# A change to a kernel

A Trainium2 kernel in raw Bass. Each change is traced through the code before it is run; then its result is given, and at the end why.

## The inputs

From the reference program:

~~~python
D_MODEL = 1024
BATCH = 1
SEQ = 256
DEPTH = 1
GRID_W = 64
CTX_LEN = 256
HEAD_DIM = 64
GLA_WIDTH = D_MODEL // 4
RWKV_WIDTH = D_MODEL // 4
SSD_WIDTH = D_MODEL - GLA_WIDTH - RWKV_WIDTH
GLA_HEADS = GLA_WIDTH // HEAD_DIM
GLA_DV = HEAD_DIM
GLA_DK = HEAD_DIM // 2
GLA_KEY_WIDTH = GLA_HEADS * GLA_DK
GLA_GATE_RANK = 16
GLA_GATE_TAU = 16.0
GLA_CHUNK = 16
RWKV_HEADS = RWKV_WIDTH // HEAD_DIM
RWKV_N = HEAD_DIM
RWKV_DECAY_RANK = 32
RWKV_A_RANK = 32
RWKV_GATE_RANK = 64
RWKV_DECAY_SCALE = 0.606531
RWKV_LN_EPS = 64e-5
SSD_HEADS = SSD_WIDTH // HEAD_DIM
SSD_P = HEAD_DIM
SSD_N = 128
SSD_GROUPS = 2
SSD_CONV = 4
SSD_CHUNK = 64
N_EXPERTS = 32
TOP_K = 4
D_FF = D_MODEL
SWIGLU_LIMIT = 7.0
SWIGLU_ALPHA = 1.702
NORM_EPS = 1e-6
GLA_COLS = 2 * GLA_KEY_WIDTH + 2 * GLA_WIDTH + 2 * GLA_GATE_RANK
RWKV_COLS = 3 * RWKV_WIDTH + 2 * RWKV_DECAY_RANK + RWKV_A_RANK + RWKV_GATE_RANK
SSD_XBC = SSD_WIDTH + 2 * SSD_GROUPS * SSD_N
IN_COLS = GLA_COLS + RWKV_COLS + SSD_COLS
~~~

The reference program's inputs, by name, type and shape:

~~~text
x: float32 [1, 256, 1024]
c: float32 [1, 1024]
ctx: float32 [1, 256, 1024]
c_ctx: float32 [1024]
w_ada: float32 [1, 1024, 6144]
b_ada: float32 [1, 6144]
norm1_g: float32 [1, 1024]
norm2_g: float32 [1, 1024]
w_in: float32 [1, 1024, 3280]
gla_gate_w: float32 [1, 2, 16, 128]
gla_gate_b: float32 [1, 2, 128]
gla_norm_g: float32 [1, 4, 64]
rw_mu: float32 [1, 2, 928]
rw_w0: float32 [1, 2, 256]
rw_w2: float32 [1, 2, 32, 256]
rw_a0: float32 [1, 256]
rw_a2: float32 [1, 32, 256]
rw_g2: float32 [1, 64, 256]
rw_kk: float32 [1, 256]
rw_ka: float32 [1, 256]
rw_rk: float32 [1, 4, 64]
rw_lnx_g: float32 [1, 4, 64]
rw_lnx_b: float32 [1, 4, 64]
ssd_conv_w: float32 [1, 4, 1024]
ssd_conv_b: float32 [1, 1024]
ssd_dt_bias: float32 [1, 2, 8]
ssd_a_log: float32 [1, 2, 8]
ssd_d: float32 [1, 8]
ssd_norm_g: float32 [1, 512]
w_out: float32 [1, 1024, 1024]
router_w: float32 [1, 1024, 32]
router_b: float32 [1, 32]
moe_w_gu: float32 [1, 32, 1024, 2048]
moe_b_gu: float32 [1, 32, 2048]
moe_w_down: float32 [1, 32, 1024, 1024]
moe_b_down: float32 [1, 32, 1024]
final_norm_g: float32 [1024]
~~~

## The kernel

This version passes the check below. Parts that the changes do not touch are left out, as marked.

~~~python
from contextlib import ExitStack
import concourse.bass as bass
import numpy as np
from concourse import mybir
from concourse.alu_op_type import AluOpType as ALU
F32 = mybir.dt.float32
I32 = mybir.dt.int32
ACT = mybir.ActivationFunctionType
P = 128
D, L, NT = 1024, 256, 512
KD = D // P
GRID_W = 64
DECAY = 0.606531
E, TOPK, FF, SLOTS = 32, 4, 1024, 64
LOWEST = -3.0e38
EXTRA = L * TOPK // SLOTS
WORDS = 53152
RING = 8
# ... lines 19 to 33 left out
def constants():
    u, t = np.arange(P)[:, None], np.arange(P)[None, :]
    same = u // 64 == t // 64
# ... lines 37 to 46 left out
    last[:, 65] = (np.arange(P) // E + 1) * SLOTS
# ... lines 48 to 58 left out
        self.full, self.free, self.at = full, free, {}
# ... lines 60 to 68 left out
        g, _, before, _ = self.at[name]
# ... lines 70 to 79 left out
        g, _, before, _ = self.at[name]
        eng.wait_ge(self.free[g], before + parts)
    def emptied(self, eng, name):
        g, _, _, after = self.at[name]
# ... lines 84 to 108 left out
    at = {}
# ... lines 110 to 121 left out
DOUBLINGS = 6
# ... lines 123 to 141 left out
def rwkv_round_table():
    t = []
    def both(name, bank, parts=1):
# ... lines 145 to 147 left out
    def prepare(s, part):
        if part == 0:
            both(f"cu{s}", upper)
        if part == 1:
            both(f"ab{s}", lower)
        if part == 2:
            both(f"ak{s}", lower)
        if part == 3:
            both(f"bk{s}", lower)
            both(f"at{s}", upper)
        if part == 4:
            both(f"bv{s}", lower)
    def conclude(s, part):
        if part == 0:
            both(f"qg{s}", lower)
        if part == 1:
            both(f"mt{s}", lower)
        if part == 2:
            both(f"nv{s}", lower)
        if part == 3 and s > 0:
            both(f"rs{2 * s}", lower)
        if part == 4 and s < 3:
            both(f"rs{2 * s + 1}", lower)
        if part == 5 and s >= 2:
            both(f"ol{s}", lower)
    for part in range(4):
        prepare(0, part)
    for s in range(4):
# ... lines 176 to 180 left out
        if s:
            for part in range(5):
                conclude(s - 1, part)
# ... lines 184 to 189 left out
    for part in (0, 1, 2, 3, 5):
        conclude(3, part)
    t.append(("ro", 0, 1))
    return t
def hybrid_block(nc, a):
    with ExitStack() as ctx:
        sem = lambda name: ctx.enter_context(nc.semaphore(name))
        arena = ctx.enter_context(nc.sbuf_tensor("arena", [P, WORDS], F32))
        ints = ctx.enter_context(nc.sbuf_tensor("ints", [P, 2 * EXTRA + 8], I32))
        PS = ctx.enter_context(nc.psum_tensor("PS", [P, 8, 512], F32))
# ... lines 200 to 291 left out
        PLAIN, TURNED, SERIES = 0, 1, 2
# ... lines 293 to 311 left out
        over = lambda first, n: Area(first.offset, first.offset + n)
# ... lines 313 to 328 left out
        hg = mb_.take(2, KD, 2 * SLOTS)
        h2k, bgrow = ma.take(2, D), ma.take(FF)
        bdn, m5r, fgr = bgrow, hg[:, 1].rearrange("p k t -> p (k t)"), held[1][:, 0:D]
        this_e = ma.take(SLOTS)
# ... lines 333 to 339 left out
        after = lambda first, n: Area(first.offset, first.offset + n)
        masks = Area(C_TXB * P, C_IOTA * P)
        m5h, glu, lin, sgm = (masks.take(512) for _ in range(4))
        biases = after(w0b, 768)
        act_, selw = biases.take(512), biases.take(2, 2, SLOTS)
        factors = after(W2A, 1024)
        ye, actT = factors.take(512), factors.take(4, 2, SLOTS)
        rows = after(csil, 768)
        SW, sel = rows.take(2, L), rows.take(2, 2 * SLOTS)
        gT = after(rtw, 256).take(L)
        small_masks = after(C[:, C_SMALL, :], 256)
        rt1, rt2 = small_masks.take(2, E), small_masks.take(2, E)
        left = small_masks.take(2, E + 4)
        BD = slice(64, 64 + E)
        rtwA = lin[:, 0:KD * E].rearrange("p (k e) -> p k e", k=KD)
        r2 = small[:, 46:48]
        partial = glu[:, 0:L]
        msk3 = act_[:, 0:192].rearrange("p (a b) -> p a b", a=2)
        by_half = small[:, 53:57]
        ring_start = first_blocks + [slots[0], slots[2], slots[4]] + [xT.rearrange("p k t -> p (k t)"), after_cat]
        ring = [arena[:, ap.offset:ap.offset + 4096] for ap in ring_start] + held
        result = ring[0][:, 0:2 * D].rearrange("p (a b) -> p a b", a=2)
        full = [sem(f"pair_full{g}") for g in range(5)]
        free = [sem(f"pair_free{g}") for g in range(5)]
        R = Rounds(round_table(), full, free)
        bank_full = [sem(f"bank_full{g}") for g in range(8)]
        bank_free = [sem(f"bank_free{g}") for g in range(8)]
        Q = Rounds(rwkv_round_table(), bank_full, bank_free)
        named = lambda names: [sem(n) for n in names.split()]
        ident_in = sem("ident_in")
        consts_in, params_in, x_in, mats_in, xT_in = named("consts_in params_in x_in mats_in xT_in")
        late_in, hg_part = sem("late_in"), sem("hg_part")
        zeroed = sem("zeroed")
        slot_full = {s: sem(f"slot_full{s}") for s in (0, 1, 2, 3, 4, 5, 12, 13)}
        ring_full = [sem(f"ring_full{r}") for r in range(RING + 2)]
        ring_free = [sem(f"ring_free{r}") for r in range(RING + 2)]
        slot_free = {s: sem(f"slot_free{s}") for s in (0, 1, 2, 3, 4, 5, 12, 13)}
        vec_step, act_step, moe_vec = named("vec_step act_step moe_vec")
        pool_step, kk_norm, shift_init = named("pool_step kk_norm shift_init")
        silu_c, squares1, var1, root_ready, diag_ready, mod_ready = named("silu_c squares1 var1 root_ready diag_ready mod_ready")
        conv_init, conv_silu = named("conv_init conv_silu")
        h_by_vec, h_by_act = named("h_by_vec h_by_act")
        dt_abs, dt_exp, dt_ready, ctx_w, xw_ready = named("dt_abs dt_exp dt_ready ctx_w xw_ready")
        E_ready, w_ready, ssq_ready, sn_std = named("E_ready w_ready ssq_ready sn_std")
        gz_abs, gz_exp, g_ready, gkw_ready, qi_exp, qi_ready = named("gz_abs gz_exp g_ready gkw_ready qi_exp qi_ready")
        lv_arg, lv_exp, lk_ready, level_half, gsq_ready, gn_std, gla_done = named("lv_arg lv_exp lk_ready level_half gsq_ready gn_std gla_done")
        rw_tanh, rz_sig, lw_ready, kk_sq, rw_pre, gate_sig = named(
            "rw_tanh rz_sig lw_ready kk_sq rw_pre gate_sig")
        rw_in, squares_ready, cat_ready, ssd_done = named("rw_in squares_ready cat_ready ssd_done")
        block_parts, out_parts = named("block_parts out_parts")
        first_out, half_by_token, sums_ready = named("first_out half_by_token sums_ready")
        hats_ready, diag_set, series_set = named("hats_ready diag_set series_set")
        rows_ready, = named("rows_ready")
        rt_max, rt_exp, mask_ready, gates_ready, onehot_ready = named("rt_max rt_exp mask_ready gates_ready onehot_ready")
        sel_ready, selw_ready, gathered, hg_ready, glu_ready, sig_ready, act_ready = named(
# ... lines 395 to 401 stand in the diff
                return PS[:, 7, 0:min(n, 512)]
            return PS[:, 2 * g:2 * g + 2, :].rearrange("p a b -> p (a b)")[:, 0:n]
        def bank_of(name):
            return PS[:, 2 * R.group(name) + 1, :]
        def o_of(h):
            return h % 2 * 2 + h // 2
        def bank(name, n=512):
            return PS[:, Q.group(name), 0:n]
        def kept(j):
            return slice(PLAIN, SERIES + 1) if j < DOUBLINGS - 2 else slice(PLAIN, SERIES + 1, 2) if j == DOUBLINGS - 2 else slice(SERIES, SERIES + 1)
        def doubled(name, u, j):
            return PS[:, Q.group(name) + u, 0:384].rearrange("p (m x t) -> p m x t", m=2, x=3)[:, :, kept(j), :]
        def banks(name, n):
            b = Q.group(name)
            return PS[:, b:b + 2, 0:n].rearrange("p b (c y) -> p b c y", c=2)
        def small_mask(i, *shape):
            m = C[:, C_SMALL:C_SMALL + 3, :].rearrange("p a b -> p (a b)")[:, 64 * i:64 * i + 64]
            for _ in shape:
                m = m.unsqueeze(1)
            return m.to_broadcast([P, *shape, 64])
        def tile_of(s, d):
            return TILE_ORDER[d][s]
        def tile_cols(s, d):
            return slice(tile_of(s, d) * P, tile_of(s, d) * P + P)
        def lat_cols(s, d):
            return slice((tile_of(s, d) - 2) * P, (tile_of(s, d) - 1) * P)
        def state(d, i):
            return Nv[d][:, d, :, :] if i == 1 else Sh[d][:, i - 2, :, :]
        def chunk_of(i, d):
            return i % 2 if d == 0 else 1 - i % 2
        def Cb(i, n=1):
            return C[:, i:i + n, :].rearrange("p a b -> p (a b)")
        loads = [(s, 2, "ada", 2 * m) for m, s in enumerate((0, 2, 4, 12))]
        def streamed(kind, n):
            return (2 * ((n + 1) % 2), 2, "in", n) if kind == "in" else (4 + n % 2, 1, "ada", n)
        used, n_ada = [], 8
        for g, names in enumerate(W_GROUPS):
            for name in names:
                for j in range(len(PROJ[name])):
                    if name == names[-1] and j == len(PROJ[name]) - 1:
                        used.append(("in", g))
                    for _ in range(ADA_LOAD_AFTER.get((name, j), 0)):
                        used.append(("ada", n_ada))
                        n_ada += 1
        loads += [streamed(kind, n) for kind, n in (("in", 0), ("ada", 8), ("in", 1), ("ada", 9))]
        loads += [streamed(kind, n + 2) for kind, n in used if n + 2 < (len(W_GROUPS) if kind == "in" else 24)]
        loads += [(2 + n, 1, "out", n) for n in range(4)]
        base = [0] * 14
        holder = [None] * 14
        place, before = {}, {}
        for s, width, kind, n in loads:
            before[kind, n] = sorted({h for h in holder[s:s + width] if h})
            base[s] += 1
# ... lines 455 to 467 left out
        def ring_at(m, i, s, past=False):
            q = PER * i + s
            r, used = q % RING, q // RING
            here = isinstance(m, int) and m == AHEAD
            if here and q in (4, 5):
                return RING + q - 4, 0
            if r in (4, 5) and (here or past):
                used -= 1
            return r, m * 3 + used
# ... lines 477 to 480 left out
        def _(sp):
# ... lines 482 to 484 left out
            def load_ada(n):
                s = place["ada", n][0]
                slot_wait("ada", n)
                if n < 8:
                    first = arena[:, slots[s].offset:slots[s].offset + 4096]
                    sp.dma_start(first, a["ada_first"][n // 2].rearrange("p k c -> p (k c)")).then_inc(slot_full[s], 16)
# ... lines 491 to 509 left out
            def load_slot(r, e, s):
                src = gu_k[bass.ds(e, 1), s, :, :] if s < 4 else dn_k[bass.ds(e, 1), s - 4, :, :]
                sp.dma_start(ring[r], src.rearrange("a p c -> p (a c)")).then_inc(ring_full[r], 16)
            def load_part(r, e, s, x):
                at = slice(512 * x, 512 * x + 512)
                src = gu_k[bass.ds(e, 1), s, :, :].rearrange("a p c -> p (a c)")[:, at]
                sp.dma_start(ring[r][:, at], src).then_inc(ring_full[r] if x == 7 else block_parts, 16)
# ... lines 517 to 544 left out
            for x in range(2):
                sp.dma_start(bgrow[32 * x:32 * x + E, :], a["moe_b_gu"][0, :, FF * x:FF * x + FF]).then_inc(late_in, 16)
# ... lines 547 to 555 left out
            for q in range(RING, PER * GROUP):
                r, used = q % RING, q // RING
                sp.wait_ge(ring_free[r], used)
                load_slot(r, q // PER, q % PER)
            def load_group(m, past=False):
                for i in range(GROUP):
                    for s in range(PER):
                        r, used = ring_at(m, i, s, past)
                        if r < RING:
                            sp.wait_ge(ring_free[r], used)
# ... lines 566 to 573 left out
            with sp.If(extra > 0):
                with sp.Fori(0, extra) as j:
                    e = sp.value_load(ints[0:1, bass.ds(j + 8, 1)], min_val=0, max_val=E - 1)
                    for s in range(PER):
                        r, used = extra_at(j, s)
                        sp.wait_ge(ring_free[r], used)
                        load_slot(r, e, s)
            for i in range(2):
                sp.wait_ge(out_ready, i + 1)
                sp.dma_start(a["out"][0, i * P:(i + 1) * P, :], result[:, i, :]).then_inc(out_done, 16)
            sp.wait_ge(out_done, 32)
# ... lines 585 to 644 left out
        def _(act):
# ... lines 646 to 873 left out
            for half in range(2):
                for t in range(2):
# ... lines 876 to 880 left out
                    act.activation(h2k[:, t, at], pair(f"xk{t}")[:, at], ACT.Square, scale=D ** -0.5,
                                   accum_out=by_half[:, 2 * half + t:2 * half + t + 1]).then_inc(sums_ready, 1)
# ... lines 883 to 899 left out
            def copy_gathered(half, count, buffer, bank):
                act.wait_ge(gathered, count)
                for j in range(4):
                    k = 4 * half + j
                    ins = act.activation(hg[:, buffer, k, :], PS[:, bank, P * j:P * j + P], ACT.Identity,
# ... lines 905 to 914 left out
            def copy_selT(n, buffer):
                act.wait_ge(selT_done, n + 1)
                act.copy(SW[:, buffer, :], PS[:, 3, 0:L]).then_inc(sw_ready, 1)
            def expert(m, i, gathers):
# ... lines 919 to 922 left out
                copy_actT(n, 0, PS[:, 3, 0:256])
                if gathers:
                    copy_gathered(i % 2, n + 3, (i // 2 + 1) % 2, 2)
                copy_actT(n, 1, PS[:, 0, 0:256])
            def extra_expert(j):
                n = j + E
                act.wait_ge(gathered, j + (E + 1))
                for k in range(KD):
                    ins = act.activation(hg[:, 1, k // 2, SLOTS * (k % 2):SLOTS * (k % 2) + SLOTS], PS[:, 2, SLOTS * k:SLOTS * k + SLOTS], ACT.Identity,
# ... lines 932 to 938 left out
                copy_actT(n, 0, PS[:, 3, 0:256])
                copy_actT(n, 1, PS[:, 0, 0:256])
# ... lines 941 to 956 left out
            for i in range(2):
                act.wait_ge(scattered, i + 1)
                act.activation(h2k[:, i, :], PS[:, 4 + 2 * i:6 + 2 * i, :].rearrange("p a b -> p (a b)"), ACT.Square, scale=D ** -0.5,
                               accum_out=small[:, 16 + i:17 + i]).then_inc(f_sq, 1)
                act.wait_ge(f_sq, i + 1)
# ... lines 962 to 978 left out
        def _(dve):
# ... lines 980 to 1342 left out
            def outputs_out(s):
                for d in range(2):
# ... lines 1345 to 1348 left out
                    y = PS[:, Q.group(name):Q.group(name) + 2, 0:256].rearrange("p b (x c t) -> p b x c t", x=2, c=2)
# ... lines 1350 to 1434 left out
            R.arrived(dve, "rt")
            R.drained("rt", dve.tensor_copy(partial, pair("rt", L)))
            dve.wait_ge(sums_ready, 4)
            dve.scalar_tensor_tensor(out=r2, in0=by_half[:, 0:2], scalar=EPS, in1=by_half[:, 2:4], op0=ALU.add, op1=ALU.add).then_inc(sums_ready, 1)
            dve.wait_ge(root_ready, 3)
            run(dve.reciprocal(r2, r2))
            R.arrived(dve, "rs")
            for t in range(2):
                ins = dve.scalar_tensor_tensor(out=lgt[:, t, :], in0=pair("rs")[:, E * t:E * t + E], scalar=r2[:, t:t + 1], in1=router_row,
                                               op0=ALU.mult, op1=ALU.add)
                if t == 0:
                    step(ins)
            R.drained("rs", ins)
            R.emptied(dve, "rs")
            for i in range(2):
                step(dve.max(top8[:, i, :], lgt[:, i, :]))
            settle()
            step(dve.memset(top8[:, :, TOPK:8], LOWEST))
            bce = lambda c: c.to_broadcast([P, 2, E])
            dve.tensor_tensor(rt1, lgt, bce(top8[:, :, 0:1]), ALU.subtract).then_inc(rt_max, 1)
            settle()
            for i in range(2):
                step(dve.match_replace(out=left[:, i, :], in_to_replace=top8[:, i, :], in_values=wide[:, i, :], imm_value=-LOWEST))
            settle()
            dve.tensor_tensor(rt2, left[:, :, 0:E], lgt, ALU.not_equal).then_inc(mask_ready, 1)
            dve.wait_ge(mask_ready, 1)
            dve.tensor_copy(msk3.rearrange("p a (r e) -> p a r e", r=3), rt2.unsqueeze(2).to_broadcast([P, 2, 3, E])).then_inc(mask_ready, 1)
            dve.wait_ge(rt_exp, 1)
            run(dve.tensor_tensor(gates, rt1, rt2, ALU.mult))
            run(dve.tensor_reduce(small[:, 34:36], gates, mybir.AxisListType.X, ALU.add))
            run(dve.reciprocal(small[:, 34:36], small[:, 34:36]))
            dve.tensor_tensor(gates, gates, bce(small[:, 34:36].unsqueeze(2)), ALU.mult).then_inc(gates_ready, 1)
            R.arrived(dve, "pos")
            R.drained("pos", dve.scalar_tensor_tensor(out=spos, in0=pair("pos", 64).rearrange("p (a b) -> p a b", a=2), scalar=1.0, in1=rt2, op0=ALU.add, op1=ALU.mult))
            R.emptied(dve, "pos")
            run(dve.tensor_scalar(spos, spos, -1.0, None, ALU.add))
            slot_ids = C[:, C_IOTA, :][:, 0:SLOTS]
            def select_pair(first):
                for i in range(2):
                    for b in range(2):
                        ins = dve.tensor_scalar(sel[:, i, SLOTS * b:SLOTS * b + SLOTS], slot_ids, spos[:, i, bass.ds(first + b, 1)], r2[:, i:i + 1], ALU.is_equal, ALU.mult)
                        ins.then_inc(sel_ready, 1)
            select_pair(0)
            cd = cand[0:96, :]
            lastc = C[:, C_IOTA, :]
            R.arrived(dve, "gt")
            step(dve.tensor_scalar(cd[:, 0:1], bank_of("gt")[0:96, 256:257], lastc[0:96, 66:67], None, ALU.is_gt))
            R.drained("gt", dve.tensor_copy(gT[BD, :], bank_of("gt")[BD, 0:L]))
            def weigh_tokens(e, pos):
                for i in range(2):
                    ins = dve.tensor_scalar(selw[:, i, :, :], slot_ids.unsqueeze(1).to_broadcast([P, 2, SLOTS]), pos(i), gates[:, i, bass.ds(e, 1)],
                                            ALU.is_equal, ALU.mult)
                    ins.then_inc(selw_ready, 1)
# ... lines 1488 to 1500 stand in the diff
                    dve.wait_ge(moe_vec, at + 1)
                    dve.scalar_tensor_tensor(out=lin[:, cols], in0=lin[:, cols], scalar=1.0, in1=glu[:, cols], op0=ALU.add, op1=ALU.mult).then_inc(moe_vec, 1)
                    dve.wait_ge(moe_vec, at + 2)
                    dve.wait_ge(sig_ready, n * 2 + (half + 1))
                    dve.tensor_tensor(act_[:, cols], lin[:, cols], sgm[:, cols], ALU.mult).then_inc(act_ready, 1)
            def expert(m, i, weighs, selects, closing=None, past=False):
                n = m * GROUP + i
# ... lines 1508 to 1514 stand in the diff
                if selects:
                    dve.wait_ge(gathered, n + 3)
                    select_pair(n + 3)
                if closing:
                    closing()
                r, used = ring_at(m, i, 5, past)
                dve.wait_ge(ring_free[r], used + 1)
                dve.tensor_tensor(ye, PS[:, 3, :], m5h, ALU.mult).then_inc(ye_ready, 1)
            def extra_expert(j, e):
                dve.wait_ge(selT_done, j + E)
                for i in range(2):
                    dve.tensor_scalar(xpos[:, i:i + 1], spos[:, i, bass.ds(e, 1)], ibase[:, bass.ds(j + E, 1)], None, ALU.subtract).then_inc(extra_pos, 1)
                dve.wait_ge(extra_pos, j * 2 + 2)
                for i in range(2):
                    dve.tensor_scalar(sel[:, i, 0:SLOTS], slot_ids, xpos[:, i:i + 1], r2[:, i:i + 1], ALU.is_equal, ALU.mult).then_inc(sel_ready, 1)
                weigh_tokens(e, lambda i: xpos[:, i:i + 1])
                def up_done():
                    r, used = extra_at(j, 3)
                    dve.wait_ge(ring_free[r], used + 1)
                activate(j + E, up_done)
                r, used = extra_at(j, 5)
                dve.wait_ge(ring_free[r], used + 1)
                dve.tensor_tensor(ye, PS[:, 3, :], m5h, ALU.mult).then_inc(ye_ready, 1)
            weigh_tokens(0, pos_of(0))
            dve.wait_ge(late_in, 48)
            R.emptied(dve, "m5")
            dve.tensor_tensor(bdn[BD, :], bdn[BD, :], m5r[BD, :], ALU.mult).then_inc(bias_gated, 1)
            dve.wait_ge(gathered, 2)
            select_pair(2)
            def overflow_places():
                R.arrived(dve, "idx")
                R.drained("idx", dve.tensor_copy(cd[:, 1:2], bank_of("idx")[0:96, 0:1]))
                R.emptied(dve, "idx")
                dve.tensor_scalar(onehot[0:96, :], lastc[0:96, 0:EXTRA], cd[:, 1:2], cd[:, 0:1], ALU.is_equal, ALU.mult).then_inc(onehot_ready, 1)
            def overflow_list():
                R.arrived(dve, "lst")
                step(dve.tensor_copy(ints[:, 0:1], bank_of("lst")[:, 0:1]))
                step(dve.tensor_copy(ints[:, 8:8 + EXTRA], bank_of("lst")[:, 16:16 + EXTRA]))
                dve.wait_ge(zeroed, 2)
                R.drained("lst", dve.tensor_copy(ibase[:, E:E + EXTRA], bank_of("lst")[:, 32:32 + EXTRA]))
            def gains(half):
                R.arrived(dve, f"fg{half}")
                R.drained(f"fg{half}", dve.tensor_copy(fgr[:, 512 * half:512 * half + 512], bank_of(f"fg{half}")))
            LAST = E // GROUP - 1
            with dve.Fori(0, AHEAD) as m:
                for i in range(GROUP):
                    expert(m, i, True, i % 2 == 1)
            for i in range(GROUP):
                expert(AHEAD, i, True, i % 2 == 1, (overflow_places, lambda: gains(0), overflow_list, lambda: gains(1))[i])
            with dve.Fori(AHEAD + 1, LAST) as m:
                for i in range(GROUP):
                    expert(m, i, True, i % 2 == 1, None, True)
            for i in range(GROUP):
# ... lines 1568 to 1576 left out
            for i in range(2):
                y = PS[:, 4 + 2 * i:6 + 2 * i, :].rearrange("p a b -> p (a b)")
                dve.wait_ge(root_ready, 4 + i)
                run(dve.reciprocal(small[:, 42 + i:43 + i], small[:, 18 + i:19 + i]))
                dve.scalar_tensor_tensor(out=result[:, i, :], in0=y, scalar=small[:, 42 + i:43 + i], in1=fgr, op0=ALU.mult, op1=ALU.mult).then_inc(out_ready, 1)
        @block.tensor
        def _(pe):
            owed = []
            def mm(out, lhsT, rhs, start=True, stop=True, skip=False):
                ins = pe.matmul(out, lhsT, rhs, start=start, stop=stop, skip_group_check=skip)
                return ins
# ... lines 1588 to 1597 left out
            def modulation(n):
# ... lines 1599 to 1602 left out
                for j in range(4):
                    at = slots[s].offset + 512 * j + 2048 * (n % 2)
                    ins = mm(pair("ada0")[32 * j:32 * j + 32, 0:512], csil[:, n, :], arena[:, at:at + 512], start=n == 0, stop=n == 7, skip=True)
# ... lines 1606 to 1620 left out
            def modulation_sums(i, part):
                if part == 0:
# ... lines 1623 to 1625 left out
                for m in range(4 * part, 4 * part + 4):
                    ins = mm(pair(f"mt{i}")[:, m:m + 1], mod_products[:, m, :], Cb(C_ONE)[:, 0:1])
                if part == 3:
# ... lines 1629 to 1650 left out
            def time_steps():
                R.claim(pe, "dtp")
                pe.wait_ge(mats_in, 16)
                for k in range(KD):
                    j = k % 4
                    w = dtw_and_next[:, 16 * k:16 * k + 32]
                    ins = mm(pair("dtp")[32 * j:32 * j + 32, 0:512], w, hT[:, k, :], start=k < 4, stop=k >= 4, skip=True)
# ... lines 1658 to 1689 left out
            def level(i, part):
                name = f"l{i}"
                if part == 0:
# ... lines 1693 to 1698 left out
                for s in range(2):
                    t = 1 - s if i == 1 else s
                    for hh in range(2):
                        rows = slice(32 * (2 * part + hh), 32 * (2 * part + hh) + 32)
                        at = 512 * hh + 256 * part + s * P
                        ins = mm(pair(name)[:, at:at + P], src[rows, 0, s * P:s * P + P], src[rows, 1, t * P:t * P + P])
                if part == 0:
# ... lines 1706 to 1791 left out
            def head_pair(q):
# ... lines 1793 to 1801 left out
                for i, ((lo, hi), of) in enumerate(terms):
                    for hh in range(2):
                        h = 2 * q + hh
                        ins = mm(pair(f"yp{q}")[64 * hh:64 * hh + 64, lo:hi], *of(h, slice(64 * h, 64 * h + 64)),
                                 start=i == 0, stop=i == len(terms) - 1, skip=True)
# ... lines 1807 to 1821 left out
            def head_sums(part):
                if part == 0:
# ... lines 1824 to 1828 left out
                for t, cols, terms in sums[2 * part:2 * part + 2]:
                    for i, (m, u) in enumerate(terms):
                        ins = mm(pair("cc")[:, 16 * t + cols.start:16 * t + cols.stop], Cb(m), adt[:, u, cols], start=i == 0, stop=i == len(terms) - 1)
                if part == 3:
# ... lines 1833 to 1840 left out
            def gla_out():
# ... lines 1842 to 1845 left out
                for q in range(2):
                    for p in range(2):
                        h = 2 * q + p
                        for t in range(2):
                            mm(pair("go")[64 * p:64 * p + 64, 256 * q:256 * q + 256], gvk[:, 2 + t, 64 * h:64 * h + 64], att[:, h, t, :],
                               start=t == 0, stop=False, skip=True)
                    for d in range(2):
                        ins = mm(pair("go")[:, 256 * q:256 * q + 256], gSt[:, d, P * q:P * q + P], qI[:, d, :], start=False, stop=d == 1, skip=True)
# ... lines 1854 to 1903 left out
            for part in range(4):
                project_in("rk", 1, range(2 * part, 2 * part + 2))
                modulation_sums(2, part)
# ... lines 1907 to 1946 left out
            for x, rows in enumerate((A2, mod[:, 24:32, 0])):
                for i in range(2):
                    for half in range(2):
                        ins = mm(pair("cr")[64 * half:64 * half + 64, 64 + 8 * x + i:72 + 8 * x + i:2],
                                 Cb(C_ID).rearrange("p (q i) -> p i q", i=2)[:, i, :], rows[:, half:8:2], skip=True)
# ... lines 1952 to 1966 left out
            def mix_matrices(s):
                for d in range(2):
# ... lines 1969 to 1972 left out
                    out = PS[:, Q.group(name):Q.group(name) + 2, :]
# ... lines 1974 to 1982 left out
            def key_matrices(s):
                for d in range(2):
                    name, lat = f"ak{s}{d}", s >= 2
                    Q.claim(pe, name)
                    out = PS[:, Q.group(name):Q.group(name) + 2, :]
# ... lines 1988 to 2019 left out
            def double(s, j, d):
# ... lines 2021 to 2028 left out
                def out(r, u):
                    return PS[halves(u), Q.group(name) + r, 0:384].rearrange("p (m x t) -> p m x t", m=2, x=3)
                for r, u in tiles:
                    mm(out(r, u)[:, :, SERIES, :], ident[halves(r), halves(r)], XT[d][halves(r), s % 2, u, :, SERIES, :], stop=False, skip=True)
                for m in range(2):
                    if j < DOUBLINGS - 1:
                        for r, u in tiles:
                            x = XT[d][halves(r), s % 2, u, m]
                            mm(out(r, u)[:, m, PLAIN, :], x[:, TURNED, :], x[:, PLAIN, :], start=False, stop=False, skip=True)
                    first = TURNED if j < DOUBLINGS - 2 else SERIES
                    for r, u in tiles:
                        x = XT[d][halves(r), s % 2, u, m]
                        ins = mm(out(r, u)[:, m, first:SERIES + 1, :], x[:, PLAIN, :], x[:, first:SERIES + 1, :], start=False, stop=m == 1, skip=True)
# ... lines 2042 to 2055 left out
            def transitions(s, upper):
                for d in range(2):
# ... lines 2058 to 2062 left out
                    out = PS[:, Q.group(name):Q.group(name) + 2, :]
# ... lines 2064 to 2068 left out
            def updates(s):
                for d in range(2):
                    name, tt = f"nv{s}{d}", tile_of(s, d)
                    Q.claim(pe, name)
                    out = PS[:, Q.group(name):Q.group(name) + 2, :]
                    for c in range(2):
                        for x in range(2):
                            for p in range(2):
                                for q in range(2):
                                    h = 2 * c + p
                                    mv = QG[d][halves(q), o_of(h), 0, :] if x else Vt[halves(q), tt, 64 * h:64 * h + 64]
                                    ins = mm(out[halves(p), q, 64 * c:64 * c + 64], bt_of(s, d, 1 - x, q, h), mv, start=x == 0, stop=x == 1, skip=True)
# ... lines 2081 to 2091 left out
            def outputs(s):
                for d in range(2):
                    name, tt = f"ol{s}{d}", tile_of(s, d)
                    Q.claim(pe, name)
                    out = PS[:, Q.group(name):Q.group(name) + 2, :]
                    for c in range(2):
# ... lines 2098 to 2101 left out
                        for x in range(2):
                            for p in range(2):
                                for q in range(2):
                                    h = 2 * c + p
                                    st = QG[d][halves(q), o_of(h), 0, :] if x else Vt[halves(q), tt, 64 * h:64 * h + 64]
                                    ins = mm(out[halves(p), q, P + 64 * c:P + 64 * c + 64], st, (mb if x else mk)[d][halves(q), s - 2, o_of(h), :],
                                             start=x == 0, stop=x == 1, skip=True)
# ... lines 2109 to 2164 left out
            for tt in (2, 3):
                for q in range(2):
                    for c in range(2):
                        at = L * c + P * (tt - 2) + 64 * q
                        for d in range(2):
                            s = TILE_ORDER[d].index(tt)
                            i = 2 * s + (q if d == 0 else 1 - q)
                            for p in range(2):
                                ins = mm(bank("ro")[halves(p), at:at + 64], state(d, i)[halves(p), c, :], rhop[d][halves(p), s - 2, q, c, :],
                                         start=d == 0, stop=d == 1, skip=True)
            Q.filled("ro", ins)
            def project(i, tiles_k):
                for k in tiles_k:
# ... lines 2178 to 2183 left out
                    for j in range(4):
                        m = 4 * i + j
                        ins = mm(pair(f"w{i}")[:, L * j:L * j + L], w[:, m * P:m * P + P], cat[:, k, :],
                                 start=k == 4 and j % 2 == 0, stop=k == 3, skip=True)
# ... lines 2188 to 2204 left out
            for j in (4, 6):
                for k in (2, 3):
                    w = slots[place["out", 1][0]].rearrange("p (k c) -> p k c", k=2)[:, k % 2, :]
                    for m in (j, j + 1):
                        ins = mm(pair("w1")[:, L * (m - 4):L * (m - 4) + L], w[:, m * P:m * P + P], cat[:, k, :], start=False, stop=k == 3, skip=True)
# ... lines 2210 to 2219 left out
            def router_by_block(i):
                if i == 0:
                    R.claim(pe, "rt")
                for k in range(4 * i, 4 * i + 4):
                    j = k % 4
                    ins = mm(pair("rt")[32 * j:32 * j + 32, 0:L], rtwA[:, k, :], xT[:, k, :], start=k < 4, stop=k >= 4, skip=True)
                if i == 1:
                    R.filled("rt", ins)
            def residual(t, i):
                if i == 0:
                    R.claim(pe, f"xk{t}")
                for k in range(4 * i, 4 * i + 4):
                    ins = mm(pair(f"xk{t}")[:, k * P:k * P + P], xT[:, k, t * P:t * P + P], ident, start=k % 4 == 0, stop=False, skip=True)
# ... lines 2233 to 2244 left out
            router_by_block(1)
            R.claim(pe, "rs")
            R.emptied(pe, "rt")
            for t in range(2):
                ins = mm(pair("rs")[:, E * t:E * t + E], partial[:, t * P:t * P + P], C[:, C_IOTA, 96:128])
            R.filled("rs", ins)
            R.claim(pe, "m5")
            R.filled("m5", spread_columns(pair("m5"), lambda k: mod[:, 40 + k, 0:1]))
            R.claim(pe, "pos")
            pe.wait_ge(mask_ready, 1)
            mm(pair("pos")[:, 0:E], Cb(C_TX), rt2[:, 0, :])
            mm(pair("pos")[:, E:2 * E], Cb(C_ONE), rt2[:, 0, :], stop=False)
            R.filled("pos", mm(pair("pos")[:, E:2 * E], Cb(C_TX), rt2[:, 1, :], start=False))
            for name in ("xk0", "xk1"):
                R.emptied(pe, name)
            def scatter(buffer, ts, last=False):
                for t in ts:
                    for half in range(2):
                        rows = slice(64 * half, 64 * half + 64)
                        ins = mm(PS[:, 4 + 2 * t + half, :], SW[rows, buffer, t * P:t * P + P], ye[rows, :], start=False, stop=last, skip=True)
                return ins
            def weighted_bias(t):
                pe.wait_ge(bias_gated, 1)
                for half in range(2):
                    mm(PS[:, 4 + 2 * t + half, :], gT[BD, t * P:t * P + P], bdn[BD, 512 * half:512 * half + 512], start=False, stop=False, skip=True)
            def keep_warm(n, bank=2):
                for _ in range(n):
                    mm(PS[:, bank, 0:P], ident, ident)
            def gather(half, bank):
                for k in range(4):
                    for t in range(2):
                        ins = mm(PS[:, bank, P * k:P * k + P], h2k[:, t, (4 * half + k) * P:(4 * half + k) * P + P], sel[:, t, :], start=t == 0, stop=t == 1)
                ins.then_inc(gathered, 1)
            def up(n, at, hidden, between, by_halves=False):
                for k in range(KD):
                    r, used = at(k // 2)
                    if k % 2 == 0:
                        pe.wait_ge(ring_full[r], used * 16 + 16)
                    if by_halves and k == 4:
                        pe.wait_ge(hg_ready, n + 2)
                        between()
                    w = ring[r][:, 2048 * (k % 2):2048 * (k % 2) + 2048]
                    for x in range(2):
                        for half in range(2):
                            ins = mm(PS[64 * half:64 * half + 64, x, :], hidden(k),
                                     w[:, 1024 * x + 512 * half:1024 * x + 512 * half + 512], start=k == 0, stop=k == 7, skip=True)
                    if k % 2 == 1:
                        ins.then_inc(ring_free[r], 1)
                    if k == 0 and not by_halves:
                        between()
                    if k == 3:
                        pe.wait_ge(te_ready, n + 1)
                        for x in range(2):
# ... lines 2298 to 2303 stand in the diff
                    ins = pe.transpose(PS[:, 3, t * P:t * P + P], selw[:, t, :, :].rearrange("p a b -> p (a b)"), ident)
                ins.then_inc(selT_done, 1)
            def turn(n, half, dst):
                pe.wait_ge(act_ready, n * 2 + (half + 1))
                if half == 0:
                    pe.wait_ge(sw_ready, n + 2)
# ... lines 2310 to 2321 stand in the diff
                            ins = mm(PS[64 * half:64 * half + 64, 3, :], actT[:, k, h, :], w[:, k, 512 * half:512 * half + 512],
                                     start=h == 0 and k == 0, stop=h == 1 and k == 3, skip=True)
                    ins.then_inc(ring_free[r], 1)
            def expert(m, i, gathers, opening=None, aside=None, past=False):
                n = m * GROUP + i
                at = lambda s: ring_at(m, i, s, past)
                first = isinstance(m, int) and n == 0
                def scatter_before():
                    if not first:
                        pe.wait_ge(ye_ready, n + 1)
                        pe.wait_ge(sw_ready, n + 1)
                        scatter((i + 1) % 2, (0,))
# ... lines 2334 to 2340 stand in the diff
                    scatter((i + 1) % 2, (1,))
                turn(n, 0, PS[:, 3, 0:256])
                if gathers:
                    if i % 2 == 0:
                        pe.wait_ge(sel_ready, n * 2 + 8)
                    pe.wait_ge(hg_ready, n + 2)
                    gather(i % 2, 2)
                turn(n, 1, PS[:, 0, 0:256])
                if aside:
                    aside()
                down(n, at)
            def final_gains(half):
                name = f"fg{half}"
                R.claim(pe, name)
                for k in range(4):
                    ins = mm(bank_of(name)[:, k * P:k * P + P], pc[:, 80 + 4 * half + k:81 + 4 * half + k].to_broadcast([P, P]), ident)
                R.filled(name, ins)
            def extra_expert(j):
                n = j + E
                at = lambda s: extra_at(j, s)
                pe.wait_ge(ye_ready, n + 1)
                pe.wait_ge(sw_ready, n + 1)
                scatter(1, (0, 1))
                select_back(n)
                pe.wait_ge(sel_ready, j * 2 + (2 * E + 2))
                for k in range(KD):
                    for t in range(2):
                        ins = mm(PS[:, 2, SLOTS * k:SLOTS * k + SLOTS], h2k[:, t, k * P:k * P + P], sel[:, t, 0:SLOTS], start=t == 0, stop=t == 1)
                ins.then_inc(gathered, 1)
                pe.wait_ge(hg_ready, j + (E + 1))
                packed = hg[:, 1, 0:4, :].rearrange("p k t -> p (k t)")
                up(n, at, lambda k: packed[:, SLOTS * k:SLOTS * k + SLOTS], lambda: None)
                turn(n, 0, PS[:, 3, 0:256])
                turn(n, 1, PS[:, 0, 0:256])
                down(n, at)
            def gates_by_expert():
                R.claim(pe, "gt")
                pe.wait_ge(mask_ready, 2)
                for t in range(2):
                    mm(bank_of("gt")[0:96, 256:257], msk3[:, t, :], C[:, C_ONE, 0:1], start=t == 0, stop=t == 1)
                pe.wait_ge(late_in, 48)
                pe.wait_ge(gates_ready, 1)
                for t in range(2):
                    ins = mm(bank_of("gt")[BD, t * P:t * P + P], gates[:, t, :], ident, skip=True)
                R.filled("gt", ins)
            def overflow_places():
                R.claim(pe, "idx")
                R.filled("idx", mm(bank_of("idx")[0:96, 0:1], C[0:96, C_TX, 0:96], cand[0:96, 0:1]))
            def overflow_list():
                R.claim(pe, "lst")
                pe.wait_ge(onehot_ready, 1)
                mm(bank_of("lst")[:, 0:1], C[0:96, C_ONE, :], cand[0:96, 0:1])
                mm(bank_of("lst")[:, 16:32], C[0:96, C_IOTA, 64:65].to_broadcast([96, P]), onehot[0:96, :])
# ... lines 2394 to 2426 left out
            for t in range(2):
                scatter(1, (t,), last=True).then_inc(scattered, 1)
_KEPT = ["moe_w_gu", "moe_b_gu", "moe_w_down", "moe_b_down"]
def lay_out(inputs):
    one = {name: np.asarray(value)[0] for name, value in inputs.items() if name not in ("c", "c_ctx", "final_norm_g")}
# ... lines 2432 to 2436 left out
    columns = [rows(one["b_ada"]), rows(inputs["c"]), rows(inputs["c_ctx"]), rows(one["norm1_g"]), rows(one["norm2_g"]),
               rows(inputs["final_norm_g"])]
# ... lines 2439 to 2479 left out
~~~

## The check

Each version is built for the chip and then run in the instruction-level simulator with its race detector on. The run must end, and the outputs must be finite and agree with the reference within bounds. A version can fail by a data race, a semaphore race, a deadlock, NaN or inf, wrong values, a read of memory that it has not written, or a refusal by the build. The simulator fills memory that was never written with NaN and refuses most reads of bytes that still belong to an earlier tile. The race detector takes semaphore waits and drains, with what follows from them, as order. Queue order serves between TensorE's matmuls and transposes, except in the row-tile case below; on another engine it does not order a compute instruction's write after an earlier compute instruction's read, whatever the distance. It also counts as data races, when nothing orders them, two engines on one PSUM bank and 32-partition quadrant, reads included; two matmuls from different row tiles of one tiling mode into one bank and quadrant; and two Pool instructions in which different Q7 cores both read or both write the same 16 partitions, the cores being counted from each operand's start partition. A wait on an engine's compute instruction covers its earlier compute instructions. Most reads of SBUF or PSUM bytes last written under another tensor's name are refused, padding included.

## Change 1, to the kernel above

~~~diff
--- before.py
+++ after.py
@@ -395,7 +395,7 @@
             "sel_ready selw_ready gathered hg_ready glu_ready sig_ready act_ready")
         ye_ready, selT_done, sw_ready, scattered, bias_gated = named("ye_ready selT_done sw_ready scattered bias_gated")
         actT_done, actT_ready, te_ready, extra_pos = named("actT_done actT_ready te_ready extra_pos")
-        f_sq, out_ready, out_done = named("f_sq out_ready out_done")
+        f_sq, out_ready, out_done, half_up = named("f_sq out_ready out_done half_up")
         def pair(name, n=1024):
             g = R.group(name)
             if g == 4:
@@ -1488,13 +1488,20 @@
                 dve.tensor_copy(this_e[0:2 * E, :], lastc[0:2 * E, bass.ds(e + 96, 1)].to_broadcast([2 * E, SLOTS])).then_inc(te_ready, 1)
             def pos_of(e):
                 return lambda i: spos[:, i, bass.ds(e, 1)]
-            def activate(n, up_done):
-                up_done()
+            def activate(n, up_done, by_halves=False):
+                if not by_halves:
+                    up_done()
                 for half in range(2):
                     cols = slice(256 * half, 256 * half + 256)
                     at = n * 4 + 2 * half
                     by_rest = lambda ap: ap[:, cols].rearrange("p (k q) -> p q k", k=2)
                     of_half = lambda x: PS[:, x, :].rearrange("p (q k) -> p q k", k=4)[:, :, 2 * half:2 * half + 2]
+                    if by_halves:
+                        of_half = lambda x: PS[:, half, 256 * x:256 * x + 256].rearrange("p (q k) -> p q k", k=2)
+                        if half == 0:
+                            dve.wait_ge(half_up, 1)
+                        else:
+                            up_done()
                     dve.tensor_scalar(by_rest(glu), of_half(0), LIMIT, None, ALU.min).then_inc(glu_ready, 1)
                     dve.tensor_scalar(by_rest(lin), of_half(1), LIMIT, -LIMIT, ALU.min, ALU.max).then_inc(moe_vec, 1)
                     dve.wait_ge(glu_ready, n * 2 + (half + 1))
@@ -1508,7 +1515,7 @@
                 def up_done():
                     r, used = ring_at(m, i, 3, past)
                     dve.wait_ge(ring_free[r], used + 1)
-                activate(n, up_done)
+                activate(n, up_done, isinstance(m, int) and n == E - 1)
                 if weighs:
                     dve.wait_ge(selT_done, n + 1)
                     weigh_tokens(n + 1, pos_of(n + 1))
@@ -2298,6 +2305,33 @@
                             for half in range(2):
                                 mm(PS[64 * half:64 * half + 64, x, :], this_e[32 * x:32 * x + E, :],
                                    bgrow[32 * x:32 * x + E, 512 * half:512 * half + 512], start=False, stop=False, skip=True)
+            def up_by_halves(n, at, hidden, between):
+                by_half = lambda ap, hf: ap.rearrange("p (q k) -> p q k", k=4)[:, :, 2 * hf:2 * hf + 2]
+                def part(k, hf):
+                    w = ring[at(k // 2)[0]][:, 2048 * (k % 2):2048 * (k % 2) + 2048]
+                    for x in range(2):
+                        for half in range(2):
+                            ins = mm(PS[64 * half:64 * half + 64, hf, 256 * x:256 * x + 256].rearrange("p (q k) -> p q k", k=2), hidden(k),
+                                     by_half(w[:, 1024 * x + 512 * half:1024 * x + 512 * half + 512], hf),
+                                     start=k == 0 and x == 0, stop=k == 7, skip=True)
+                    return ins
+                for j in range(4):
+                    r, used = at(j)
+                    pe.wait_ge(ring_full[r], used * 16 + 16)
+                    for k, hf in ((2 * j, 0), (2 * j + 1, 0), (2 * j, 1), (2 * j + 1, 1)) if j == 3 else ((2 * j, 0), (2 * j, 1), (2 * j + 1, 0), (2 * j + 1, 1)):
+                        ins = part(k, hf)
+                        if (k, hf) == (7, 0):
+                            ins.then_inc(half_up, 1)
+                    ins.then_inc(ring_free[r], 1)
+                    if j == 0:
+                        between()
+                    if 1 <= j < 3:
+                        x = j - 1
+                        pe.wait_ge(te_ready, n + 1)
+                        for hf in range(2):
+                            for half in range(2):
+                                mm(PS[64 * half:64 * half + 64, hf, 256 * x:256 * x + 256].rearrange("p (q k) -> p q k", k=2), this_e[32 * x:32 * x + E, :],
+                                   by_half(bgrow[32 * x:32 * x + E, 512 * half:512 * half + 512], hf), start=False, stop=False, skip=True)
             def select_back(n):
                 pe.wait_ge(selw_ready, n * 2 + 2)
                 for t in range(2):
@@ -2310,12 +2344,14 @@
                 for c in range(2):
                     ins = pe.transpose(dst[:, c * P:c * P + P], act_[:, (2 * half + c) * P:(2 * half + c + 1) * P], ident)
                 ins.then_inc(actT_done, 1)
-            def down(n, at):
+            def down(n, at, second_turn=None):
                 for h in range(2):
                     r, used = at(4 + h)
                     pe.wait_ge(ring_full[r], used * 16 + 16)
                     w = ring[r].rearrange("p (k c) -> p k c", k=4)
                     for k in range(4):
+                        if h == 0 and k == 2 and second_turn:
+                            second_turn()
                         if h == 0 and k % 2 == 0:
                             pe.wait_ge(actT_ready, n * 2 + (k // 2 + 1))
                         for half in range(2):
@@ -2334,7 +2370,14 @@
                     select_back(n)
                 if i % 2 == 0:
                     pe.wait_ge(hg_ready, n + (1 if first else 2))
-                up(n, at, lambda k: hg[:, i // 2, k, SLOTS * (i % 2):SLOTS * (i % 2) + SLOTS], scatter_before, first)
+                tokens_of = lambda k: hg[:, i // 2, k, SLOTS * (i % 2):SLOTS * (i % 2) + SLOTS]
+                if isinstance(m, int) and n == E - 1:
+                    up_by_halves(n, at, tokens_of, scatter_before)
+                    scatter((i + 1) % 2, (1,))
+                    turn(n, 0, PS[:, 3, 0:256])
+                    down(n, at, lambda: turn(n, 1, PS[:, 0, 0:256]))
+                    return
+                up(n, at, tokens_of, scatter_before, first)
                 if opening:
                     opening()
                 if not first:
~~~

### Trace

1. The hunks.
- Hunk 1: new semaphore `half_up`.
- Hunk 2: `activate` gains `by_halves`; VectorE reads `PS[:, half, 256*x:256*x+256]` (banks 0, 1); half 0 waits `half_up >= 1`, half 1 calls `up_done()`.
- Hunk 3: `by_halves` is true only for integer `m` and `n == 31`.
- Hunk 4: `up_by_halves` writes banks 0 and 1 (bank = `hf`, column block = `x`), reads `ring`, `hg`, `this_e`, `bgrow`; increments `half_up`, `ring_free`.
- Hunk 5: `down` calls `second_turn` at `h == 0, k == 2`.
- Hunk 6: expert 31 on TensorE runs `up_by_halves`, `scatter`, `turn(n, 0)`, `down` with the second turn inside, then returns.

2. Reach. `E = 32`, the tuple of four closings gives `GROUP = 4`, `LAST = 7`. The trailing `for i in range(GROUP):` on VectorE has its body left out; the new branch is taken at `m = 7, i = 3`. `half_up` is incremented once and waited once with value 1: no ambiguity. `ring_free` still gets one increment per `at(j)`, j = 0..3, as in `up` at odd `k`.

3. Column mapping. Old: bank `x` holds 512 columns c = 4q + k; VectorE takes k in `2*half..2*half+1`. New: `by_half(w[...512 columns], hf)` picks [128 q, 2 k] with k in `2*hf..2*hf+1`, 256 moving columns, written to bank `hf`, columns `256*x + 2q + k'`. VectorE views the same block as `(q k)` with `k=2`, shape [128, 128, 2], matching `by_rest`. `of_half(0)` and `of_half(1)` are called in the iteration that defines the lambda, so `half` binds correctly. The bias uses the same `by_half` on `bgrow`. The values map one to one. Output is 256 fp32 columns inside one bank, start partitions 0 or 64.

4. Written-bits. Can `start=k == 0 and x == 0` leave the `x = 1` block accumulating on stale data? In `part(0, 0)`: (x0, half0) starts and clears bank 0 on quadrants 0-1; (x0, half1) starts on quadrants 2-3; (x1, half0/1) have no start. The Trainium skill, "PSUM — Partial Sum Buffer", states that a first matmul clears the bits of the whole bank on the quadrants it writes, so the `x = 1` columns find bits clear and overwrite. `part(0, 1)` does the same in bank 1. `between()` after j = 0 writes banks 4, 5 (`scatter`) and 3 (`select_back`), not 0 or 1. Accumulation holds, and all 512 columns are written before VectorE reads.

5. VectorE against TensorE on banks 0 and 1. At j = 3 the order is (6,0), (7,0), (6,1), (7,1). `half_up` sits on the last matmul of (7,0); later matmuls write bank 1 only, while VectorE reads bank 0. The bias matmuls are issued at j = 1 and 2, earlier. Half 1 waits `ring_free[r] >= used + 1` for slot 3, carried by the last matmul of (7,1). The second turn overwrites `PS[:, 0, 0:256]` after `act_ready >= 2n + 2 = 64`, which follows both VectorE reads of bank 0. These pairs are ordered.

6. Row tiles in the bias matmuls. `this_e[32*x:32*x+E]` has K = 32: row tile 0 for x = 0, row tile 32 for x = 1, both with 64 output columns, hence one tiling mode. In `up` they went to bank `x`, different banks. Now x = 0 (j = 1) and x = 1 (j = 2) both write banks 0 and 1, quadrants 0-3. The check counts this pair as a race unless ordered, and queue order does not serve across row tiles. Does a wait lie between them?
TensorE sequence: j = 1 parts, `ring_free` increment on the last matmul of (3,1), `te_ready >= 32`, four bias matmuls of row tile 0 with no increment; `ring_full` wait for slot `at(2)`; sixteen full-row matmuls; `te_ready >= 32` again; four bias matmuls of row tile 32.
`te_ready >= 32` was already met at j = 1 and follows nothing later. The `ring_full` wait for `at(2)` follows the load, which `load_group` issues after `ring_free[r] >= used`, the release of that slot eight positions earlier (`RING = 8`, six slots an expert), by expert 30. It does not follow the j = 1 bias. No semaphore orders the two groups.
What lies between is sixteen matmuls with K = 128 into the same banks and quadrants. Those use the full row range, another tiling mode, so bias(0) against full and full against bias(32) are each pairs that queue order serves; chained, they order the two bias groups, if the detector chains them. The Trainium skill, "TensorE: Matmul & The Clock Gate", states that matmuls start and end in program order, and a full-row matmul occupies all row groups, so the two tiles cannot overlap on the array. The placement at separate `j` values produces this separation. Whether the detector still pairs them, since they write disjoint columns, is not settled by the printed lines. This stays a possible race.

7. Bank 3 in the reordered `down`. `turn(n, 0, PS[:, 3, 0:256])` waits `act_ready >= 63` and `sw_ready >= 33`. `down` at h0, k0 waits `actT_ready >= 63` before overwriting bank 3, so ScalarE's copy of turn 0 is complete. At k2, `second_turn` waits `act_ready >= 64`, transposes into bank 0, then `actT_ready >= 64` follows. The transposes touch bank 0 only, so the open group in bank 3 keeps its bits. ScalarE's read of bank 0 is separated from VectorE's reads through `act_ready`, the turn and `actT_done` (the body of `copy_actT` is left out). Counts of `actT_done` are unchanged: two.

8. Deadlock. `act_ready 63` needs `half_up` and `sig_ready`, which needs `glu_ready`; all precede on TensorE. `act_ready 64` needs `ring_free` slot 3, issued before turn 0. No cycle forms.

9. Early start of VectorE. It now writes `glu`, `lin`, `act_` after `half_up` rather than `up_done`. `half_up` is on a TensorE matmul issued after expert 30's turns, and a wait covers earlier instructions of that engine, so `act_` is free. Bank 0 at the start of `up_by_halves`: `down(30)` waited `actT_ready >= 62`; bank 1 was released through `act_ready >= 62`.

10. Dropped calls. The early return skips `opening`, `aside` and the gather. A gather at n = 31 would serve experts beyond 31; the call site for the last group is left out. `scatter` for t = 1 is kept and relies on the waits in `scatter_before`.

11. Weighing. No fault is certain. Mapping, written-bits, semaphore counts and bank handoffs close on printed lines. The riskiest new access is the row-tile-32 bias matmul into banks also written from row tile 0; it is separated by `if 1 <= j < 3: x = j - 1`, which puts sixteen full-row matmuls between the groups. The forecast is a pass, with a data race from step 6 as the main alternative.

Verdict before the run: it passes the check (chance of passing: 62 in 100).

### Result

The version failed with a data race.

~~~text
PsumBankConflict: PSUM bank conflict (core 0): PE WRITE(PS) and the earlier PE WRITE(PS) both use PSUM bank 0, partitions 0-31, and nothing orders them: the earlier instruction is PE instruction #4587 and engine PE is only synchronized with PE instructions through #4550. PSUM collision: two Tensor Engine matmuls from different row tiles (stationary operands at SBUF partitions 0 and 32, tiling mode 32x64) write the same PSUM bank quadrant (partitions 0-63 and 0-63) without ordering. The PE array runs different row tiles of one tiling mode concurrently; on trn2 this is NRT error 1004 (PSUM_COLLISION) at 4 or more fp32 columns per matmul and silently wrong sums at 1-2 columns.
Prior Instruction I-7801 :  PE Matmult wait:S[te_ready]>=32 out=[dt.float32@PS_set:[[4096, 64], [1, 256]]] in=[dt.float32@arena_set+25006:[[53152, 32], [4, 128], [1, 2]], dt.float32@arena_set+26030:[[53152, 32], [1, 64]]] start_tensor_calc=False stop_tensor_calc=False tile_size=(32, 64) tile_position=(0, 0) 
Current Instruction I-7823 :  PE Matmult wait:S[te_ready]>=32 out=[dt.float32@PS_set+256:[[4096, 64], [1, 256]]] in=[dt.float32@arena_set+1725870:[[53152, 32], [4, 128], [1, 2]], dt.float32@arena_set+1726894:[[53152, 32], [1, 64]]] start_tensor_calc=False stop_tensor_calc=False tile_size=(32, 64) tile_position=(32, 0) 
~~~

## Trying a fix

Step 6 found this pair: I-7801 is the `x = 0` bias matmul (row tile 0), I-7823 the `x = 1` one (row tile 32), both in bank 0; matmuls between do not order them. TensorE must wait on the first group's completion; `half_up` can carry it.

~~~diff
--- before.py
+++ after.py
@@ -1500,5 +1500,5 @@
                         of_half = lambda x: PS[:, half, 256 * x:256 * x + 256].rearrange("p (q k) -> p q k", k=2)
                         if half == 0:
-                            dve.wait_ge(half_up, 1)
+                            dve.wait_ge(half_up, 2)
                         else:
                             up_done()
@@ -2329,8 +2329,12 @@
                         x = j - 1
                         pe.wait_ge(te_ready, n + 1)
+                        if x == 1:
+                            pe.wait_ge(half_up, 1)
                         for hf in range(2):
                             for half in range(2):
-                                mm(PS[64 * half:64 * half + 64, hf, 256 * x:256 * x + 256].rearrange("p (q k) -> p q k", k=2), this_e[32 * x:32 * x + E, :],
-                                   by_half(bgrow[32 * x:32 * x + E, 512 * half:512 * half + 512], hf), start=False, stop=False, skip=True)
+                                ins = mm(PS[64 * half:64 * half + 64, hf, 256 * x:256 * x + 256].rearrange("p (q k) -> p q k", k=2), this_e[32 * x:32 * x + E, :],
+                                         by_half(bgrow[32 * x:32 * x + E, 512 * half:512 * half + 512], hf), start=False, stop=False, skip=True)
+                        if x == 0:
+                            ins.then_inc(half_up, 1)
             def select_back(n):
                 pe.wait_ge(selw_ready, n * 2 + 2)
~~~

The wait before the `x = 1` group covers all four row-tile-0 matmuls, so banks 0 and 1 are both ordered. `half_up` now reaches 1 there and 2 at `(7, 0)`, which is issued after the TensorE wait; VectorE asks for 2, so the counts are unambiguous. The wait depends only on earlier TensorE work and cannot deadlock. The remaining risk is a second fault in the reordered tail that the first one hid. Chance of passing: 87 in 100.

The patched version passed the check.

The run confirms that a TensorE wait on the row-tile-0 bias matmuls closes the race, and that `half_up` can serve both engines with VectorE waiting for 2. The patch supplies real completion order, so it cures the fault; the patched version was not run on a chip. It gives up the chance to issue the `x = 1` bias matmuls before the `x = 0` ones complete. The halved `up` and the moved second turn stay.

## Why change 1 failed

The check serves queue order between TensorE's matmuls and transposes "except in the row-tile case below", so a pair from different row tiles of one tiling mode in one bank and quadrant needs a wait or an explicit drain. In `up` the bank was `x`, one per row tile, which protected the same operands. The Trainium skill, "PSUM — Partial Sum Buffer", leaves synchronising row tiles on one bank to software, and also states that matmuls start and complete in program order. Whether tiles this far apart collide on a chip was not run.

The trace in hindsight. Step 6 found the pair and established "No semaphore orders the two groups." It then discounted this: "chained, they order the two bias groups, if the detector chains them." That was assumed without support. The check names no exception for matmuls in between or for disjoint columns. With its rule, the printed `32 * x` rows, bank `hf` and the already met `te_ready >= 32` decide the case, so "not settled by the printed lines" was false.

The remark that "the two tiles cannot overlap on the array" was an inference about the chip and did not bear on the detector. Step 11 made `if 1 <= j < 3: x = j - 1` the separation of the two groups, which it is not for this check, and its "No fault is certain" was false as well. Its claim that the "bank handoffs close on printed lines" was false too: the two row tiles shared banks with no wait, and step 7 rests in part on the left-out body of `copy_actT`. The orderings in steps 5 and 7 and the absence of a cycle in step 8 hold, and the patched version passed with them unchanged apart from the `half_up` count and the added TensorE wait.

To carry over. When a change re-maps PSUM so that matmuls from different row tiles of one tiling mode land in one bank and quadrant, look for a TensorE wait that follows the completion of the earlier tile's matmuls. For this check, disjoint columns and full-row matmuls issued in between do not order the pair.
